# A change to a kernel

A Trainium2 kernel in Tile. Each change is traced through the code before it is run; then its result is given, and at the end why.

## The inputs

From the reference program:

~~~python
D_MODEL = 1024
BATCH = 1
SEQ = 256
DEPTH = 1
HEAD_DIM = 64
ROT_DIM = HEAD_DIM // 4
ROPE_THETA = 500000.0
NORM_EPS = 1e-6
NSA_HEADS = 8
NSA_KV_GROUPS = 2
NSA_GROUP_SIZE = NSA_HEADS // NSA_KV_GROUPS
CMP_BLOCK = 32
CMP_STRIDE = 16
SEL_BLOCK = 64
SEL_TOPN = 16
WINDOW = 512
NSA_Q_CHUNK = 32
MOBA_HEADS = 8
MOBA_BLOCK = 256
MOBA_TOPK = 3
MOBA_Q_CHUNK = 16
D_FF = 4 * D_MODEL
NSA_WIDTH = NSA_HEADS * HEAD_DIM
KV_WIDTH = NSA_KV_GROUPS * HEAD_DIM
MOBA_WIDTH = MOBA_HEADS * HEAD_DIM
OFF_KV = NSA_WIDTH
OFF_GN = OFF_KV + 6 * KV_WIDTH
OFF_M = OFF_GN + 3 * NSA_HEADS
OFF_GM = OFF_M + 3 * MOBA_WIDTH
IN_WIDTH = OFF_GM + 2 * D_MODEL
kernel_name = "hybrid_nsa_moba_gated_block"
_drawn_inputs = setup_inputs
def setup_inputs(seed: int = 0) -> dict:
    key = jax.random.key(seed)
    ks = jax.random.split(key, 17)
    f32 = jnp.float32
    def nrm(k, shape, fan_in):
        return jax.random.normal(k, shape, f32) * (fan_in ** -0.5)
    def gain(k, shape):
        return 1.0 + 0.01 * jax.random.normal(k, shape, f32)
    L = DEPTH
    return {
        "x": jax.random.normal(ks[0], (BATCH, SEQ, D_MODEL), f32),
        "norm1_g": gain(ks[1], (L, D_MODEL)),
        "w_in": nrm(ks[2], (L, D_MODEL, IN_WIDTH), D_MODEL),
        "cmp_pe_k": 0.02 * jax.random.normal(ks[3], (L, CMP_BLOCK, HEAD_DIM), f32),
        "cmp_pe_v": 0.02 * jax.random.normal(ks[4], (L, CMP_BLOCK, HEAD_DIM), f32),
        "cmp_k_w1": nrm(ks[5], (L, CMP_BLOCK * HEAD_DIM, HEAD_DIM), CMP_BLOCK * HEAD_DIM),
        "cmp_k_w2": nrm(ks[6], (L, HEAD_DIM, HEAD_DIM), HEAD_DIM),
        "cmp_v_w1": nrm(ks[7], (L, CMP_BLOCK * HEAD_DIM, HEAD_DIM), CMP_BLOCK * HEAD_DIM),
        "cmp_v_w2": nrm(ks[8], (L, HEAD_DIM, HEAD_DIM), HEAD_DIM),
        "w_up_nsa": nrm(ks[9], (L, NSA_WIDTH, D_MODEL), NSA_WIDTH),
        "w_up_moba": nrm(ks[10], (L, MOBA_WIDTH, D_MODEL), MOBA_WIDTH),
        "w_out": nrm(ks[11], (L, D_MODEL, D_MODEL), D_MODEL),
        "norm2_g": gain(ks[12], (L, D_MODEL)),
        "w_ff1": nrm(ks[13], (L, D_MODEL, D_FF), D_MODEL),
        "w_ff2": nrm(ks[14], (L, D_FF, D_MODEL), D_FF),
        "norm_f_g": gain(ks[15], (D_MODEL,)),
    }
def setup_inputs(seed=0):
    import zlib
    import numpy as np
    out = dict(_drawn_inputs(seed))
    spreads = {}
    factors = {'norm1_g': 8.0, 'cmp_pe_k': 24.138, 'cmp_pe_v': 64.0, 'norm2_g': 32.715, 'norm_f_g': 32.15}
    for name, (base, spread) in spreads.items():
        noise = np.random.default_rng([zlib.crc32(name.encode()), seed]).standard_normal(out[name].shape)
        drawn = base * np.exp(spread * noise) if base else spread * noise
        out[name] = __import__('jax').numpy.asarray(drawn.astype(out[name].dtype))
    for name, factor in factors.items():
        out[name] = (out[name] * factor).astype(out[name].dtype)
    return out
~~~

## The kernel

This version passes the check below. Parts that the changes do not touch are left out, as marked.

~~~python
from contextlib import ExitStack
import concourse.bass as bass
import concourse.tile as tile
from concourse import mybir
from concourse._compat import with_exitstack
from concourse.masks import make_identity
F32 = mybir.dt.float32
F32R = mybir.dt.float32r
AF = mybir.ActivationFunctionType
ALU = mybir.AluOpType
AX = mybir.AxisListType.X
NEG = -3.0e38
NWARM = 14
EPS = 1e-6
NCMP = 15
NSEVEN = 14
CHUNKS = (
    [(s, i, n) for i in range(2) for s, n in (("kva", 1536), ("kvb", 1632))]
    + [(s, i, 2048) for s in ("q", "qm", "km", "vm") for i in range(2)]
    + [("gm", i, 2048) for i in range(8)]
    + [("upn", i, 2048) for i in range(2)]
    + [("upm", i, 2048) for i in range(2)]
# ... lines 23 to 27 left out
NCH = len(CHUNKS)
C_Q, C_QM, C_KM, C_VM, C_GM, C_UPN, C_UPM, C_WOUT, C_FF = (
    4, 6, 8, 10, 12, 20, 22, 24, 28)
K_MASK, K_COS, K_SIN, K_CMP, K_BDK, K_BDV, K_N = 0, 128, 160, 192, 222, 252, 380
S_PE, S_W2, S_N = 0, 32, 160
@with_exitstack
def hybrid_layer(ctx: ExitStack, tc: tile.TileContext, gxd, xr, w, w1c, small, const, gf, out):
    nc = tc.nc
    act, dve, pool, pe = nc.scalar, nc.vector, nc.gpsimd, nc.tensor
    PS = bass.MemoryType.PSUM
    wp = ctx.enter_context(tc.tile_pool(name="wp", bufs=3))
    cp = ctx.enter_context(tc.tile_pool(name="cp", bufs=1))
    ps = ctx.enter_context(tc.tile_pool(name="ps", bufs=1, space=PS))
    at_stack = ExitStack()
    ap_ = at_stack.enter_context(tc.tile_pool(name="att", bufs=1))
    early_stack = ExitStack()
    ps_e = early_stack.enter_context(tc.tile_pool(name="ps_e", bufs=1, space=PS))
    ctx.enter_context(tc.manual_schedule())
    def bank(tag, name):
        return ps.tile([128, 512], F32, name=name, tag=tag)
    turn = {"acc": ["acc0", "acc1"], "tp": ["tp", "yb"]}
    def next_bank(kind):
        t = turn[kind]
        t.append(t.pop(0))
        return bank(t[-1], kind)
    def acc_tile():
        return next_bank("acc")
    def tp_tile():
        return next_bank("tp")
    pools = {}
    def s_tile(x):
        if "s" not in pools:
            early_stack.close()
            pools["s"] = at_stack.enter_context(tc.tile_pool(name="ps_s", bufs=1, space=PS))
        return pools["s"].tile([128, 2, 512], F32, name="S" + "ab"[x])
    raw, hi, lo = {}, {}, {}
    def raw_tile(c):
        raw[c] = wp.tile([128, 2048], F32, name="raw", bufs=4)
    def load_part(c, i, parts, m=1, queue=nc.sync):
        sec, j, n = CHUNKS[c]
        a, b = i * n // parts, (i + m) * n // parts
        queue.dma_start(raw[c][:, a:b], w[sec][j, :, a:b])
    def load(n):
        if n < NCH:
            c = n ^ 1 if C_FF + 4 <= n < C_FF + 2 + 2 * NSEVEN else n
            raw_tile(c)
            load_part(c, 0, 1)
    def split(c, part, parts=2, which=""):
# ... lines 76 to 78 left out
        if c not in hi:
            hi[c] = wp.tile([128, 2048], F32R, name="whi")
            lo[c] = wp.tile([128, 2048], F32R, name="wlo")
        a, b = part * n // parts, (part + 1) * n // parts
        if which != "l":
            act.activation(hi[c][:, a:b], raw[c][:, a:b], AF.Copy)
        if which != "h":
            dve.tensor_tensor(lo[c][:, a:b], raw[c][:, a:b], hi[c][:, a:b].bitcast(F32),
                              op=ALU.subtract)
    ident = cp.tile([128, 128], F32, name="ident")
    mhalf = cp.tile([128, 4], F32, name="mhalf")
    ones = cp.tile([128, 2], F32, name="ones")
    sm = cp.tile([128, S_N], F32, name="sm")
    kc_ = cp.tile([128, K_N], F32, name="kc")
    kE = ap_.tile([128, 2, 16, 32], F32, name="kE")
    raw1 = ap_.tile([128, 64], F32, name="raw1")
    gsum = ap_.tile([128, 32], F32, name="gsum")
    bdk = ap_.tile([128, 32], F32, name="bdk")
    w1 = ap_.tile([128, 2, 16, 64], F32, name="w1", tag="w1")
    xsq = ap_.tile([128, 8, 256], F32, name="xsq", tag="early")
    gx = cp.tile([128, 16 + 2048], F32, name="gx")
    raw_tile(0)
    raw_tile(1)
    def x_part(a, b):
        c0, c1 = (16 + 256 * a if a else 0), 16 + 256 * b
        nc.sync.dma_start(gx[:, c0:c1], gxd[:, c0:c1])
# ... lines 105 to 123 left out
    one = nc.const_aps.tensor(1.0, [128, 160], F32)
    pe.matmul(warm[:, 0:160], one[:, 0:128], one, start=True, stop=True, skip_group_check=True)
    for _ in range(NWARM):
        pe.transpose(warm[:, 0:128], ident, ident)
    dve.tensor_reduce(gsum, ident.rearrange("p (g i) -> p i g", g=4), op=ALU.add, axis=AX)
    pool.memset(ones, 1.0)
    pool.memset(kE[:, :, :, 30:32], 0.0)
    pool.memset(bdk[:, 30:32], 0.0)
    xT = gx[:, 16:].rearrange("p (k q) -> p k q", k=8)
    load(3)
    load(4)
    load(5)
    nc.sync.dma_start(sm, small)
    nc.sync.dma_start(kc_, const)
    g1, g2 = gx[:, 0:8], gx[:, 8:16]
    pe_sb = sm[:, S_PE:S_PE + 32].rearrange("p (s l) -> p s l", s=2)
    w2 = sm[:, S_W2:S_W2 + 128]
    cmask = kc_[:, K_MASK:K_MASK + 128]
    cos = kc_[:, K_COS:K_COS + 32].rearrange("p (t d) -> p t d", t=2)
    sin = kc_[:, K_SIN:K_SIN + 32].rearrange("p (t d) -> p t d", t=2)
    cmpm = kc_[:, K_CMP:K_CMP + 30].rearrange("p (t i) -> p t i", t=2)
    def act_tiles(name):
        return [cp.tile([128, 2048 + e], F32R, name=name + n, tag="act" + n.upper())
                for n, e in (("h", 128), ("l", 16))]
    def act_views(tiles, o):
        return (a[:, o:o + 2048].rearrange("p (k q) -> p k q", k=8) for a in tiles)
    h_tiles = act_tiles("hT")
    hTh, hTl = act_views(h_tiles, 16)
    for kt in range(8):
        act.activation(hTh[:, kt, :], xT[:, kt, :], AF.Copy, scale=g1[:, kt:kt + 1])
        if kt == 0:
            hi[0] = wp.tile([128, 2048], F32R, name="whi")
            lo[0] = wp.tile([128, 2048], F32R, name="wlo")
            dve.tensor_copy(hi[0][:, 0:384], raw[0][:, 0:384])
            split(0, 0, 4, "l")
        dve.scalar_tensor_tensor(hTl[:, kt, :], xT[:, kt, :], g1[:, kt:kt + 1],
                                 hTh[:, kt, :].bitcast(F32), op0=ALU.mult, op1=ALU.subtract)
        if kt:
            split(kt // 4 * 2, kt % 4, 4)
        if kt < 4:
            split(1, kt, 4)
    stat = cp.tile([128, 8], F32, name="stat")
    rstd = cp.tile([128, 2], F32, name="rstd")
    rstd8 = cp.tile([128, 2], F32, name="rstd8")
    def row_squares(i):
        a = slice(2 * i, 2 * i + 2)
        act.activation(xsq[:, a], xT[:, a], AF.Square)
    def row_sums(a, b, n):
        dve.tensor_tensor(xsq[:, a:a + n], xsq[:, a:a + n], xsq[:, b:b + n], op=ALU.add)
    def row_norm():
        tp = tp_tile()
        for t in range(2):
            mm(tp[:, 2 * t:2 * t + 2], xsq[:, 0, t * 128:(t + 1) * 128], ones, True, True)
        dve.tensor_scalar(stat[:, 0:2], tp[:, 0:4:2], 1.0 / 1024, EPS, op0=ALU.mult, op1=ALU.add)
        pool.tensor_tensor(rstd, stat[:, 0:2], mhalf[:, 0:2], op=ALU.pow)
    ev = []
    def at(pos, f, *a):
        ev.append((pos, f, a))
    def run_slot(mms):
        n = len(mms)
        es = sorted(ev, key=lambda e: e[0])
        ev.clear()
        j = 0
# ... lines 187 to 194 left out
    def paired(v):
        return v.rearrange("p (a b) -> p b a", a=2)
    def tok(v, turned=False):
        return v.rearrange("p (m b a) -> p m a b" if turned else "p (m a b) -> p m a b",
                           a=2, b=128)
    def mm(o, l, r, start, stop):
        if len(r.shape) > len(o.shape):
            o = o.rearrange("p (b a) -> p b a", a=2)
        pe.matmul(o, l, r, start=start, stop=stop, skip_group_check=True)
    def mm3(o, lh, ll, rh, rl, first, last):
        return [lambda: mm(o, lh, rh, first, False),
                lambda: mm(o, lh, rl, False, False),
                lambda: mm(o, ll, rh, False, last)]
    def mm3_halves(o, lh, ll, rh, rl, first, last):
        r = mm3(o, lh, ll, rh, rl, first, last)[:int(first)]
        return r + [m for x in range(2)
                    for m in mm3(o[:, 256 * x:256 * x + 256], lh, ll,
                                 *(v[:, 128 * x:128 * x + 128] for v in (rh, rl)),
                                 first, last)[int(first):]]
    def xstat(c, n, accs, kts, ks=range(4), x=None, last=7):
        r = []
        xh, xl = x or (hTh, hTl)
        h, l = hi[c], lo[c]
        order = [(t, k) for t in range(2) for k in ks]
        if c < 6 or c == C_WOUT:
            order.sort(key=lambda e: e[1])
        for t, k in order:
            kt = kts[k]
            if True:
                lh, ll = (a[:, kt, t * 128:(t + 1) * 128] for a in (xh, xl))
                r += mm3(accs[t][:, :n], lh, ll, paired(h[:, k * n:(k + 1) * n]),
                         paired(l[:, k * n:(k + 1) * n]), kt == 0, kt == last)
        return r
    def wstat(o, c, off, nk, ncol, ah, al, ks=None, first=0, last=None):
        r = []
        last = nk - 1 if last is None else last
        for k in (range(nk) if ks is None else ks):
            a = k * ncol + off
            r += mm3(o, hi[c][:, a:a + 128], lo[c][:, a:a + 128], paired(ah[:, k, :]),
                     paired(al[:, k, :]), k == first, k == last)
        return r
    def split_events(c, hs, ls):
        for i in range(2):
            at(hs[i], split, c + 2, i, 2, "h")
        for i in range(2):
            if ls[i] <= 1:
                at(ls[i], split, c + 2, i, 2, "l")
        if ls[1] <= 1:
            at(max(ls) + 0.05, load, c + 6)
    def std_events(c):
        if c == C_QM + 1:
            split_events(c, (0.0, 0.51), (0.3, 0.52))
        elif c == C_VM + 1:
            split_events(c, (0.0, 0.06), (0.09, 0.6))
        elif 9 <= c < 20 and c % 2:
            split_events(c, (0.0, 0.07 if c == 13 else 0.06), (0.09, 0.46))
        elif 9 <= c < 20:
            split_events(c, (0.0, 0.45), (0.3, 0.8 if c > 10 else 0.92))
        else:
            split_events(c, (0.0, 0.45), (0.3, 0.46))
    kva = ap_.tile([128, 2, 128], F32, name="kva")
    kcd = ap_.tile([128, 2, 4, 2, 64], F32, name="kcd")
    kvb = ap_.tile([128, 2, 408], F32, name="kvb")
    vm = ap_.tile([128, 2, 512], F32, name="vm")
    tm = {"kva": kva, "kvb": kvb, "vm": vm}
    def evac_twice(t, acc):
        act.activation(kcd[:, t], acc[:, 0:256].rearrange("p (a d) -> p a d", a=4)[:, :, None, :]
                       .to_broadcast([128, 4, 2, 64]), AF.Copy, scale=rstd[:, t:t + 1])
    def q_scale():
        act.activation(rstd8, rstd, AF.Copy, scale=0.125)
        act.activation(stat[:, 4:6], rstd, AF.Copy, scale=0.5)
    def evac_tm(sec, t, acc, n):
        if sec == "kva":
            acc, n = acc[:, 256:384], 128
        r = rstd8 if sec in ("q", "qm") else rstd
        act.activation(tm[sec][:, t, :], acc[:, :n], AF.Copy, scale=r[:, t:t + 1])
    def rope(z, nh):
        v = z.rearrange("p t (h d) -> p t h d", d=64)
        b = lambda a: a[:, :, None, :].to_broadcast([128, 2, nh, a.shape[-1]])
        tb = ap_.tile([128, 2, 8, 16], F32, name="rope")[:, :, :nh, :]
        for o, i in ((0, 8), (8, 0)):
            dve.tensor_tensor(tb[:, :, :, o:o + 8], v[:, :, :, i:i + 8], b(sin[:, :, o:o + 8]),
                              op=ALU.mult)
        dve.tensor_tensor(v[:, :, :, 0:16], v[:, :, :, 0:16], b(cos), op=ALU.mult)
        dve.tensor_tensor(v[:, :, :, 0:16], v[:, :, :, 0:16], tb, op=ALU.add)
    def transp_heads(src, dst, *parts):
        turn_heads(src, *parts)
        turned_evac(dst, *parts)
    def turn_heads(src, *parts):
        tps = U["turned"] = [tp_tile() for _ in parts]
        for i, tp in zip(parts, tps):
            for j in range(2):
                for t in range(2):
                    pe.transpose(tp[:, j * 256 + t * 128:j * 256 + t * 128 + 128],
                                 src[:, t, (2 * i + j) * 128:(2 * i + j + 1) * 128], ident)
    def turned_evac(dst, *parts):
        for i, tp in zip(parts, U["turned"]):
            heads_evac(tp.rearrange("p (a q) -> p a q", a=2), dst, i)
    def heads_evac(v, dst, i):
        ps = slice(2 * i, 2 * i + 2)
        if not isinstance(dst, tuple):
            if i == 0:
                act.activation(dst[:, ps, :], v, AF.Copy)
            else:
                dve.tensor_copy(dst[:, ps, :], v)
            return
        split_evac(v, tuple(d[:, ps, :] for d in dst))
    def split_evac(v, dst):
        h, l = dst
        act.activation(h, v, AF.Copy)
        dve.tensor_tensor(l, v, h.bitcast(F32), op=ALU.subtract)
    def qk_tiles(name, n):
        return tuple(ap_.tile([128, n, 256], F32R, name=name + x) for x in "hl")
    def transp_k(src, dst):
        tp = tp_tile()
        for t in range(2):
            pe.transpose(tp[:, t * 128:(t + 1) * 128], src[:, t, :], ident)
        split_evac(tp[:, None, 0:256], dst)
    bdv = [ap_.tile([128, 4, 128], F32R, name="bdv" + x) for x in "hl"]
    bdv_sum = xsq[:, 0:2].rearrange("p a (g d) -> p (a g) d", d=128)
    gl = ap_.tile([128, 4, 30], F32, name="gl")
    gates = (ap_.tile([128, 56], F32, name="gates")[:, 0:48]
             .rearrange("p (b q t h) -> p b q t h", b=3, q=4, t=2))
    U = {}
    def cmp_gather():
        tps = [tp_tile() for _ in range(2)]
        for s, tp in enumerate(tps):
            for g in range(2):
                for t in range(2):
                    pe.transpose(tp[:, g * 256 + t * 128:g * 256 + t * 128 + 128],
                                 kcd[:, t, 2 * s + g].rearrange("p a d -> p (a d)"), ident)
            U["kc", s] = tp
    def gather_evac(s):
        tp = U["kc", s]
        for l2 in range(2):
            p0 = l2 * 64
            v = tp[p0:p0 + 64, l2:]
            v = bass.AP(tensor=v.tensor, offset=v.offset,
                        ap=[list(v.ap[0]), [256, 2], [2, 16], [16, 15]])
            o = kE[p0:p0 + 64, s, :, 0:30].rearrange("p l (g i) -> p g l i", g=2)
            dve.tensor_tensor(
                o, v, pe_sb[p0:p0 + 64, s, None, :, None].to_broadcast([64, 2, 16, 15]),
                op=ALU.add)
    def cmp_mlp1():
        tp = tp_tile()
        for l in range(16):
            for s in range(2):
                g = 64 * s + 32 * (l % 2)
                mm(tp[g:g + 32, 0:64], kE[:, s, l, :], w1[:, s, l, :], l < 2, l >= 14)
        act.activation(raw1, tp[:, 0:64], AF.Copy)
    def cmp_sum():
        tp = tp_tile()
        for s in range(2):
            r = slice(s * 64, (s + 1) * 64)
            mm(tp[r, 0:30], raw1[r, :], gsum[r, 0:30], True, True)
        act.activation(gl[:, 0], tp[:, 0:30], AF.Copy)
        dve.tensor_tensor(gl[:, 1], gl[:, 0], gl[:, 0], op=ALU.mult)
        dve.tensor_scalar(gl[:, 1], gl[:, 1], 0.044715, 1.0, op0=ALU.mult, op1=ALU.add)
        dve.tensor_tensor(gl[:, 1], gl[:, 1], gl[:, 0], op=ALU.mult)
        act.activation(gl[:, 2], gl[:, 1], AF.Tanh, scale=0.7978845608028654)
        dve.scalar_tensor_tensor(gl[:, 3], gl[:, 2], 1.0, gl[:, 0], op0=ALU.add, op1=ALU.mult)
    def cmp_mlp2():
        tk = tp_tile()
        mm(tk[:, 0:30], w2[0:64, :], gl[0:64, 3, :], True, True)
        groups = [slice(g * 32, g * 32 + 30) for g in range(4)]
        for r in groups:
            mm(tk[r, 128:256], gl[64:128, 3, :], w2[64:128, :], True, True)
        dve.tensor_tensor(bdk[:, 0:30], tk[:, 0:30], kc_[:, K_BDK:K_BDK + 30], op=ALU.mult)
        for g, r in enumerate(groups):
            dve.tensor_tensor(bdv_sum[r, g, :], tk[r, 128:256], kc_[r, K_BDV:K_BDV + 128],
                              op=ALU.mult)
    def bdv_high():
        act.activation(bdv[0], bdv_sum, AF.Copy)
    def bdv_low():
        dve.tensor_tensor(bdv[1], bdv_sum, bdv[0].bitcast(F32), op=ALU.subtract)
    def gate_evac():
        for t in range(2):
            g = kvb[:, t, 384:408].rearrange("p (b q h) -> p b q h", b=3, q=4)
            act.activation(gates[:, :, :, t, :], g, AF.Tanh, scale=0.5)
        f = gates.rearrange("p b q t h -> p (b q t h)")
        dve.tensor_scalar(f, f, 1.0, 0.5, op0=ALU.add, op1=ALU.mult)
    qT = ap_.tile([128, 4, 256], F32, name="qT", tag="qT")
    qrT, qmT, kmT = (qk_tiles(n, 4) for n in ("qr", "qm", "km"))
    kswT = qk_tiles("ksw", 2)
    pcs = ap_.tile([128, 2, 4, 32], F32, name="pcs")
    pool.memset(pcs[:, :, :, 30:32], 0.0)
    st4 = (ap_.tile([128, 112], F32, name="st4")[:, 0:64]
           .rearrange("p (a b h) -> p a b h", a=4, h=2))
    def cmp_scores():
        tp = ps_e.tile([128, 512], F32, name="kvbacc0")
        for p in range(4):
            mm(tp[32 * p:32 * p + 32, 0:256], bdk, qT[:, p, :], True, True)
        act.activation(kva.rearrange("p t d -> p (t d)"), tp[:, 0:256], AF.Copy)
    def cmp_softmax():
        tp = ps_e.tile([128, 512], F32, name="kvbacc1")
        for t in range(2):
            pe.transpose(tp[:, t * 128:(t + 1) * 128], kva[:, t, :], ident)
        s4 = tp[:, 0:256].rearrange("p (b x) -> p b x", x=32)[:, :, 0:30]
        s4 = s4.rearrange("p b (h i) -> p b h i", h=2)
        s = (pcs.rearrange("p t q x -> p (t q) x")[:, :, 0:30]
             .rearrange("p b (h i) -> p b h i", h=2))
        for t in range(2):
            b = slice(4 * t, 4 * t + 4)
            dve.tensor_tensor(s[:, b], s4[:, b],
                              cmpm[:, t, None, None, :].to_broadcast([128, 4, 2, NCMP]), op=ALU.add)
        each = lambda a: st4[:, a, :, :, None].to_broadcast([128, 8, 2, NCMP])
        dve.tensor_reduce(st4[:, 0], s, op=ALU.max, axis=AX)
        dve.tensor_scalar(st4[:, 0], st4[:, 0], -1.0e30, None, op0=ALU.max)
        dve.tensor_tensor(s, s, each(0), op=ALU.subtract)
        act.activation(s, s, AF.Exp)
        dve.tensor_reduce(st4[:, 1], s, op=ALU.add, axis=AX)
        dve.tensor_scalar(st4[:, 1], st4[:, 1], 1.0e-30, None, op0=ALU.max)
        dve.reciprocal(st4[:, 2], st4[:, 1])
        a, b = (st4[:, i].rearrange("p (t q) h -> p t q h", t=2) for i in (3, 2))
        dve.tensor_tensor(a, b, gates[:, 0].rearrange("p q t h -> p t q h"), op=ALU.mult)
        dve.tensor_tensor(s, s, each(3), op=ALU.mult)
    def cmp_probs_t():
        tp = tp_tile()
        for t in range(2):
            pe.transpose(tp[:, t * 128:(t + 1) * 128],
                         pcs[:, t].rearrange("p q x -> p (q x)"), ident)
        U["pcT"] = ap_.tile([128, 4, 256], F32R, name="pcT", tag="qT")[:, 0:2]
        split_evac(tp[:, 0:256], (U["pcT"][:, 0], U["pcT"][:, 1]))
    yTh, yTl = {}, {}
    def y_tiles(m, **kw):
        for y, x in ((yTh, "h"), (yTl, "l")):
            y[m] = ap_.tile([128, 4, 256], F32R, name=f"yT{x}{m}", **kw)
    y_tiles("n")
    PAIRS = [[("n", p, 1), ("n", p, 2)] for p in range(4)] + [
        [("m", p, 0), ("m", p + 1, 0)] for p in (0, 2)]
    def s_views(d, t):
        S = U[d]["S"][1 - t]
        n = 128 + 128 * t
        return S[:, :, 0:2 * n].rearrange("p j (x k) -> p j x k", x=2)
    def d_scores(d):
        U[d] = {"S": [s_tile(x) for x in range(2)], "P": ap_.tile([128, 4, 384], F32, name="P"),
                "st": ap_.tile([128, 4, 8], F32, name="ust", bufs=2)}
        rows = [slice(j * 64, (j + 1) * 64) for j in range(2)]
        kind, p, _ = PAIRS[d][0]
        if kind == "n":
            for t, n in ((1, 256), (0, 128)):
                S = s_views(d, t)
                for i, (a, b_) in enumerate(((0, 0), (0, 1), (1, 0))):
                    for j, r in enumerate(rows):
                        mm(S[:, j], qrT[a][r, p, t * 128:(t + 1) * 128], kswT[b_][r, :, 0:n],
                           i == 0, i == 2)
            return
        for x in range(2):
            for i, (a, b_) in enumerate(((0, 0), (0, 1), (1, 0))):
                for t, n in ((1, 256), (0, 128)):
                    for j, r in enumerate(rows):
                        mm(s_views(d, t)[:, j, x], qmT[a][r, p + x, t * 128:(t + 1) * 128],
                           kmT[b_][r, p + x, 0:n], i == 0, i == 2)
    def d_max(d):
        st = U[d]["st"]
        for t in (1, 0):
            S = s_views(d, t)
            v = S[:, :, :, 128 * t:128 * t + 128]
            dve.tensor_tensor(v, v, cmask[:, None, None, :].to_broadcast([128, 2, 2, 128]),
                              op=ALU.add)
            o = st[:, 1, 4 * t:4 * t + 4].rearrange("p (x j) -> p j x", x=2)
            dve.tensor_reduce(o, S, op=ALU.max, axis=AX, negate=True)
    def d_exp(d, t):
        S, st, P = s_views(d, t), U[d]["st"], U[d]["P"]
        a, b = ((0, 128), (128, 384))[t]
        for x in range(2):
            for j in range(2):
                i = t * 4 + 2 * x + j
                act.activation(P[:, 2 * x + j, a:b], S[:, j, x], AF.Exp,
                               bias=st[:, 1, i:i + 1], accum_out=st[:, 2, i:i + 1])
    def d_norm(d):
        st, P = U[d]["st"], U[d]["P"]
        dve.tensor_scalar(st[:, 2], st[:, 2], 1.0e-30, None, op0=ALU.max)
        dve.reciprocal(st[:, 3], st[:, 2])
        kind, p, _ = PAIRS[d][0]
        if kind == "n":
            v = st[:, 3].rearrange("p (t x h) -> p x t h", t=2, x=2)
            dve.tensor_tensor(v, v, gates[:, 1:3, p], op=ALU.mult)
        for t, a, c in ((0, 0, 128), (1, 128, 384)):
            v = P[:, :, a:c]
            dve.tensor_tensor(v, v, st[:, 3, 4 * t:4 * t + 4, None].to_broadcast([128, 4, c - a]),
                              op=ALU.mult)
    def d_turn(d):
        S, P = U[d]["S"], U[d]["P"]
        U[d]["PT"] = ap_.tile([128, 4, 384], F32, name="PT")
        for t, cs in ((1, (128, 256)), (0, (0,))):
            T = s_views(d, t)
            for j in range(2):
                for x in range(2):
                    for c in cs:
                        o = c % 256 if t == 0 else c - 128
                        pe.transpose(T[:, j, x, o:o + 128], P[:, 2 * x + j, c:c + 128], ident)
        if d == 0:
            U["y"] = bank("yb", "yb").rearrange("p (a q) -> p a q", a=2)
    def d_turned(d):
        v = U[d]["PT"].rearrange("p (x j) k -> p j x k", x=2)
        act.activation(v[:, :, :, 128:384], s_views(d, 1), AF.Copy)
        dve.tensor_copy(v[:, :, :, 0:128], s_views(d, 0))
    def d_trans(d):
        d_turn(d)
        d_turned(d)
    def d_cmp(d):
        kind, p, _ = PAIRS[d][0]
        if kind == "n":
            for m in mm3(U["y"][:, p % 2], bdv[0][:, p], bdv[1][:, p], U["pcT"][:, 0],
                         U["pcT"][:, 1], True, False):
                m()
    def d_pv(d):
        PT = U[d]["PT"]
        for x, (kind, p, b) in enumerate(PAIRS[d]):
            y = U["y"][:, p % 2]
            for t, n0 in ((0, 0), (1, 128)):
                for j in range(2):
# ... lines 508 to 511 left out
                    rhs = PT[:, 2 * x + j, 0:256] if t == 0 else PT[:, 2 * x + j, 256:384]
                    mm(y[j * 64:(j + 1) * 64, n0:256], v, rhs,
                       t == 0 and kind == "m", t == 1 and (kind == "m" or b == 2))
    def d_yevac(d):
        kind, p, _ = PAIRS[d][0]
        n = 1 if kind == "n" else 2
        y = U["y"][:, p % 2:p % 2 + n]
        if kind not in yTh:
            y_tiles(kind, tag="qtm", bufs=2)
        h, l = yTh[kind][:, p:p + n, :], yTl[kind][:, p:p + n, :]
        act.activation(h, y, AF.Copy)
        dve.tensor_tensor(l, y, h.bitcast(F32), op=ALU.subtract)
    def unit_events(s):
        d = (s - 9) // 2
# ... lines 526 to 548 left out
    second = [ps_e.tile([128, 512], F32, name=f"kvbacc{t}") for t in range(2)]
# ... lines 550 to 585 left out
    run_slot(xstat(3, 408, second, range(4, 8)))
    groups = [("q", C_Q), ("qm", C_QM), ("km", C_KM), ("vm", C_VM)]
    n = 512
    for sec, c0 in groups:
        if sec in ("q", "qm", "km"):
            tm[sec] = ap_.tile([128, 2, 512], F32, name="qtm", bufs=2)
        if sec == "q":
            accs = [ps_e.tile([128, 512], F32, name=f"{sec}acc{t}") for t in range(2)]
        else:
            accs = [acc_tile(), acc_tile()]
        for i in range(2):
            c = c0 + i
            if c == 4:
                at(0.0, pool.memset, bdv_sum, 0.0)
                for t in range(2):
                    at(0.0, evac_tm, "kvb", t, second[t], 408)
# ... lines 602 to 646 left out
            run_slot(xstat(c, n, accs, range(4 * i, 4 * i + 4)))
    def two_blocks(c, ah, al, late=8, whole=None):
        if late < 8:
            outs = [acc_tile()[:, 0:256] for _ in range(2)]
            whole = None
            order = [range(late), range(late, 8)]
        else:
# ... lines 654 to 661 left out
    sgs = [ap_.tile([128, 2, 1024], F32, name="sga", tag="early")]
    def gm_tanh(g, t, acc):
        if g == 2 and t == 0:
            sgs.append(ap_.tile([128, 2, 1024], F32, name="sgb", tag="w1"))
        v = sgs[g // 2][:, t, 512 * (g % 2):512 * (g % 2) + 512]
        act.activation(v, acc, AF.Tanh, scale=stat[:, 4 + t:5 + t])
# ... lines 668 to 685 left out
    def up_views(i, t):
        return [v[:, t, 512 * i:512 * i + 512] for v in sgs]
    def upn_evac(i, t, acc):
        v = up_views(i, t)[0]
        dve.scalar_tensor_tensor(v, v, 1.0, acc, op0=ALU.add, op1=ALU.mult)
    def upm_evac(i, t, acc):
        va, vb = up_views(i, t)
        dve.scalar_tensor_tensor(vb, vb, 1.0, acc, op0=ALU.add, op1=ALU.mult)
        dve.tensor_tensor(va, va, vb, op=ALU.add)
    def mix_turn(i):
        T = U["mix", i] = s_tile(i)
        for x in range(2):
            for m in range(2):
                for t in range(2):
                    a = (4 * i + 2 * x + m) * 128
                    pe.transpose(T[:, x, m * 256 + t * 128:m * 256 + t * 128 + 128],
                                 sgs[0][:, t, a:a + 128], ident)
    def mix_views(i, x):
        k = 4 * i + 2 * x
        return [U["mix", i][:, x]] + [v[:, k:k + 2].rearrange("p k q -> p (k q)")
                                      for v in (mxh, mxl)]
    def mix_high(i, x):
        T, h, _ = mix_views(i, x)
        act.activation(h, T, AF.Copy, scale=0.5)
    def mix_low(i, x):
        T, h, l = mix_views(i, x)
        dve.scalar_tensor_tensor(l, T, 0.5, h.bitcast(F32), op0=ALU.mult, op1=ALU.subtract)
    for sec, c0, kind, evac in (("upn", C_UPN, "n", upn_evac), ("upm", C_UPM, "m", upm_evac)):
        for i in range(2):
# ... lines 715 to 734 left out
    FB = {}
    xg = gx[:, 16:].rearrange("p (t d) -> p t d", t=2)
    def open_ff():
        at_stack.close()
        FB["p"] = ctx.enter_context(tc.tile_pool(name="ff", bufs=1))
        FB["o"] = ctx.enter_context(tc.tile_pool(name="ps_o", bufs=1, space=PS))
        p = FB["p"]
        p.tile([128, 96], F32, name="gap")
        FB["h2h"] = p.tile([128, 8, 256], F32R, name="h2h")
        FB["h2l"] = p.tile([128, 8, 256], F32R, name="h2l")
        p.tile([128, 16], F32, name="gap2")
        FB["gfb"] = p.tile([128, 1024], F32, name="gfb")
        FB["x1"] = p.tile([128, 2, 1024], F32, name="x1")
        FB["scr"] = p.tile([128, 1024], F32, name="fscr")
        FB["fst"] = p.tile([128, 64], F32, name="fst")
    def gamma_rows(j):
        r = slice(32 * j, 32 * j + 32)
        pool.dma_start(FB["gfb"][r], gf[None, :].to_broadcast([32, 1024]))
    def x1_add(h, t, acc):
        x, v = (a[:, t, 512 * h:512 * h + 512] for a in (xg, FB["x1"]))
        for s in (slice(0, 256), slice(256, 512)) if h and t else (slice(0, 512),):
            dve.tensor_tensor(v[:, s], x[:, s], acc[:, s], op=ALU.add)
    def x1_turn(h):
        for k2 in (2 * h, 2 * h + 1):
            T = U["x1T", k2] = o_bank(k2).rearrange("p (m q) -> p m q", m=2)
            for m in range(2):
                for t in range(2):
                    a = (2 * k2 + m) * 128
                    pe.transpose(T[:, m, t * 128:(t + 1) * 128], FB["x1"][:, t, a:a + 128], ident)
    def h2_high(h):
        for k in range(4 * h, 4 * h + 4):
            act.activation(FB["h2h"][:, k, :], U["x1T", k // 2][:, k % 2], AF.Copy,
                           scale=g2[:, k:k + 1])
    def h2_low(h):
        for k in range(4 * h, 4 * h + 4):
            dve.scalar_tensor_tensor(FB["h2l"][:, k, :], U["x1T", k // 2][:, k % 2],
                                     g2[:, k:k + 1], FB["h2h"][:, k, :].bitcast(F32),
                                     op0=ALU.mult, op1=ALU.subtract)
    def lo_late(pos, c):
        for k in range(2):
            at(pos, split, c + 2, k, 2, "l")
        at(pos + 0.01, load, c + 6)
    def o_bank(k):
        return FB["o"].tile([128, 512], F32, name=f"o{k}")
# ... lines 779 to 811 left out
        run_slot(xstat(c, 512, accs, range(4 * (i % 2), 4 * (i % 2) + 4), x=(mxh, mxl)))
    A = {}
    def squares(i, outs, whole):
        r = FB["p"].tile([128, 2, 256], F32, name="ur", bufs=2)
        aq = FB["p"].tile([128, 8, 128], F32, name="aq", bufs=2)
        A[i] = [aq]
        if whole is None:
            for m in range(2):
                act.activation(r[:, m], outs[m], AF.Relu)
        else:
            act.activation(r.rearrange("p a q -> p (a q)"), whole, AF.Relu)
        act.activation(aq[:, 0:4].rearrange("p (m a) b -> p m a b", a=2),
                       tok(r.rearrange("p m q -> p (m q)"), True), AF.Square)
    def act_parts(i, which):
        a, b = (1, 8) if i < NSEVEN else (0, 4)
        aq = A[i][0]
        if which == "h":
            if i == 0:
                FB["p"].tile([128, 64], F32, name="gap3")
            if i == 15:
                A[i] += [FB["p"].tile([128, 4, 128], F32R, name=n + "z", tag=n, bufs=2)
                         for n in ("sh", "sl")]
            else:
                A[i] += [FB["p"].tile([128, 7, 128], F32R, name=n, bufs=2) for n in ("ah", "al")]
            act.activation(A[i][1][:, 0:b - a], aq[:, a:b], AF.Copy)
        else:
            dve.tensor_tensor(A[i][2][:, 0:b - a], aq[:, a:b], A[i][1][:, 0:b - a].bitcast(F32),
                              op=ALU.subtract)
    def rstd2():
        fst = FB["fst"]
        for t in range(2):
            act.activation(FB["scr"], FB["x1"][:, t, :], AF.Square, accum_out=fst[:, t:t + 1])
        dve.tensor_scalar(fst[:, 2:4], fst[:, 0:2], 1.0 / 1024, EPS, op0=ALU.mult, op1=ALU.add)
        dve.reciprocal(fst[:, 4:6], fst[:, 2:4])
        dve.tensor_scalar(fst[:, 6:7], fst[:, 5:6], 1.0 / 32, None, op0=ALU.mult)
    W, singles = {}, {}
    def seven(c):
        return c < NCH and CHUNKS[c][0] == "ff2" and CHUNKS[c][1] < NSEVEN
    def sums(c):
        b = raw[c].rearrange("p (b n) -> p b n", b=4)
        T = W[c]
        aq = A[CHUNKS[c][1]][0]
        dve.tensor_tensor(T[:, 0], b[:, 1], b[:, 0], op=ALU.add)
        dve.tensor_tensor(aq[:, 4:6], aq[:, 1:3], aq[:, 0, None, :].to_broadcast([128, 2, 128]),
                          op=ALU.subtract)
        dve.tensor_tensor(T[:, 2], b[:, 3], T[:, 0], op=ALU.add)
        dve.tensor_tensor(aq[:, 6], aq[:, 1], aq[:, 5], op=ALU.add)
        dve.tensor_tensor(T[:, 3], b[:, 2], T[:, 2], op=ALU.add)
        dve.tensor_tensor(aq[:, 7], aq[:, 3], aq[:, 6], op=ALU.subtract)
    def wt_tile(shape, dtype, name, i):
        if i % 3 == 2:
            return cp.tile(shape, dtype, name=name + "c", tag="actH")
        return FB["p"].tile(shape, dtype, name=name, tag="wt", bufs=2)
    def sum_load(i):
        if i < NSEVEN:
            T = W[C_FF + 3 + 2 * i] = wt_tile([128, 4, 512], F32, "wt", i)
            pool.dma_start(T[:, 1], w["ff2"][i, :, 1536:2048])
            pool.dma_start(T[:, 1], w["ff2"][i, :, 0:512], accum_op=ALU.add)
    def w_singles(c, which):
        v = raw[c][:, 512:2048]
        if which == "h":
            singles[c] = [FB["p"].tile([128, 1536], F32R, name=n, tag=n, bufs=2)
                          for n in ("sh", "sl")]
            act.activation(singles[c][0], v, AF.Copy)
        else:
            dve.tensor_tensor(singles[c][1], v, singles[c][0].bitcast(F32), op=ALU.subtract)
    def w_parts(c, which):
        v = W[c].rearrange("p b n -> p (b n)")
        if which == "h":
            hi[c] = wp.tile([128, 2048], F32R, name="whi")
            lo[c] = wp.tile([128, 2048], F32R, name="wlo")
            act.activation(hi[c], v, AF.Copy)
        else:
            dve.tensor_tensor(lo[c], v, hi[c].bitcast(F32), op=ALU.subtract)
    SEVEN = (("1", 0, 0), ("7", 3, 4), ("5", 4, 3), ("6", 5, 5), ("2", 2, 1), ("3", 6, 2),
             ("4", 1, 6))
    P = {}
    def seven_mms(i, c):
        r = []
        _, ah, al = A[i]
        last = i == NSEVEN - 1
        for name, ka, kb in (SEVEN[k] for k in ((0, 3, 2, 1, 4, 5, 6) if last else range(7))):
            if kb < 3:
                h, l = (paired(x[:, kb * 512:(kb + 1) * 512]) for x in singles[c])
            else:
                h, l = (paired(x[c][:, (kb - 3) * 512:(kb - 2) * 512]) for x in (hi, lo))
            f = mm3_halves if name == SEVEN[-1][0] and not last else mm3
            r += f(P[name], ah[:, ka], al[:, ka], h, l, i == 0, last)
        return r
    def combine(step):
# ... lines 902 to 904 left out
        def into(t, s, y):
            dve.scalar_tensor_tensor(x1[:, t, s], y, fst[:, 4 + t:5 + t], x1[:, t, s],
                                     op0=ALU.mult, op1=ALU.add)
        if step == 0:
            act.activation(u, P["6"], AF.Copy)
            into(1, lo_, P["1"])
            dve.tensor_tensor(u, P["1"], u, op=ALU.subtract)
        elif step == 1:
            dve.scalar_tensor_tensor(v, u, -1.0, P["5"], op0=ALU.mult, op1=ALU.subtract)
            dve.tensor_tensor(u, u, P["7"], op=ALU.add)
            into(0, lo_, u)
        else:
            into(1, hi_, v)
            dve.tensor_tensor(v, v, P["7"], op=ALU.subtract)
            into(0, hi_, v)
    PARTS = {0: [(0, 0, 512), (0, 512, 512)], 1: [(1, 0, 512), (1, 512, 512)]}
    LAST = [(1, 512, 256), (1, 768, 256)]
    order = PARTS[0] + PARTS[1]
    ops = {}
    def ff2_mms(i, c, p):
        t, c0, n = p
        _, ah, al = A[i]
        r = []
        for k in range(2):
            a = ((1, 0), (2, 3))[k][c0 // 512] * 512
            b = slice(c0 % 512 // 2, (c0 % 512 + n) // 2)
            h, l = (paired(x[c][:, a:a + 512])[:, b] for x in (hi, lo))
            r += mm3(ops[p][:, 0:n], ah[:, 2 * k + t], al[:, 2 * k + t], h, l,
                     k == 0 and p == order[1] and i == NSEVEN,
                     k == 1 and i == 15)
        return r
    def slot_events(c):
        if seven(c + 2):
            if c + 2 == C_FF + 3:
                at(0.1, w_singles, c + 2, "h")
                at(0.12, sums, c + 2)
                at(0.15, w_parts, c + 2, "h")
                at(0.2, w_singles, c + 2, "l")
                at(0.3, load, c + 6)
                at(0.35, w_parts, c + 2, "l")
                at(0.36, sum_load, 3)
            else:
                at(0.01, w_parts, c + 2, "h")
                at(0.1, w_parts, c + 2, "l")
                at(0.11, sum_load, CHUNKS[c + 2][1] + 3)
                at(0.4, act_parts, CHUNKS[c + 2][1], "h")
                at(0.6, act_parts, CHUNKS[c + 2][1], "l")
        elif c + 2 < NCH - 1:
            if c == C_FF + 2:
                at(0.03, act_parts, 0, "h")
                at(0.07, act_parts, 0, "l")
            if c < C_FF + 2:
                if c == C_FF:
                    at(0.05, split, c + 2, 0, 2, "h")
                    at(0.06, split, c + 2, 0, 2, "l")
                    at(0.3, split, c + 2, 1, 2, "h")
                    at(0.31, split, c + 2, 1, 2, "l")
                else:
                    at(0.05, split, c + 2, 0, 1, "h")
                    at(0.46, split, c + 2, 0, 1, "l")
                at(0.51, load, c + 6)
            else:
                if seven(c + 3):
                    at(0.05, w_singles, c + 3, "h")
                    at(0.06, sums, c + 3)
                    at(0.3, w_singles, c + 3, "l")
                    at(0.31, load, c + 6)
                at(0.08, split, c + 2, 0, 1, "h")
                at(0.46, split, c + 2, 0, 1, "l")
                at(0.51, load, c + 6 + seven(c + 3))
        if c == NCH - 4:
            hi[c + 3], lo[c + 3] = (wt_tile([128, 2048], F32R, n, i)
                                    for n, i in (("whz", 14), ("wlz", 15)))
            at(0.55, split, c + 3, 0, 1)
        if c == NCH - 5:
            at(0.75, act_parts, 14, "h")
            at(0.76, act_parts, 14, "l")
    fst, x1, scr = None, None, None
    for i in range(3):
        sum_load(i)
    for c in range(C_FF, NCH - 2):
        sec, i, _ = CHUNKS[c]
        if c == C_FF:
            at(0.01, x1_add, 1, 1, accs[1])
            at(0.2, x1_turn, 1)
            at(0.21, h2_high, 1)
            at(0.22, h2_low, 1)
        slot_events(c)
        for f, a in prev:
            at(0.02, f, *a)
        prev = []
        if sec == "ff1":
            if i == 0:
                turn["acc"] = ["acc1", "tp"]
            elif i == 1:
                turn["acc"] = ["yb"]
            mms, outs, whole = two_blocks(c, FB["h2h"], FB["h2l"], 8 if i else 4)
            turn["acc"] = ["acc0"]
            run_slot(mms)
            prev = [(squares, (i, outs, whole))]
        elif i < NSEVEN:
            if i == 0:
                P.update({n: o_bank(k) for k, n in enumerate("1756")})
# ... lines 1008 to 1024 left out
    def final_a(p, j):
# ... lines 1026 to 1029 left out
        if p == LAST[1]:
            act.activation(scr[:, s], y, AF.Square, scale=fst[:, 6:7], accum_out=last_sum)
            return
        dve.scalar_tensor_tensor(x, y, fst[:, 4 + t:5 + t], x1[:, t, s], op0=ALU.mult,
                                 op1=ALU.add)
        if p == LAST[0]:
            dve.tensor_tensor_reduce(scr[:, s], x, x, 1.0 / 1024, 0.0, ALU.mult, ALU.add,
                                     st[:, j:j + 1])
            two_sums(1)
        else:
            act.activation(scr[:, s], x, AF.Square, scale=1.0 / 32, accum_out=st[:, j:j + 1])
        dve.tensor_tensor(xg[:, t, s], x, FB["gfb"][:, s], op=ALU.mult)
    def two_sums(t):
        st = fst[:, 8 + 6 * t:14 + 6 * t]
        dve.scalar_tensor_tensor(st[:, 3:4], st[:, 0:1], EPS, st[:, 1:2], op0=ALU.add,
                                 op1=ALU.add)
    def final_pow(t):
        st = fst[:, 8 + 6 * t:14 + 6 * t]
        if t:
            act.activation(st[:, 5:6], last_sum, AF.Sqrt, bias=st[:, 3:4])
            dve.reciprocal(st[:, 4:5], st[:, 5:6])
        else:
            pool.tensor_tensor(st[:, 4:5], st[:, 3:4], mhalf[:, 0:1], op=ALU.pow)
    def final_b(t, parts):
        st = fst[:, 8 + 6 * t:14 + 6 * t]
        rows = out[t * 128:(t + 1) * 128, :]
        sends = []
        for a, b, eng in parts:
# ... lines 1058 to 1060 left out
            elif t and a >= 768:
                dve.scalar_tensor_tensor(v, ops[LAST[1]][:, 0:256], st[:, 4:5], v, op0=ALU.mult,
                                         op1=ALU.mult)
            else:
                dve.tensor_scalar(v, v, st[:, 4:5], None, op0=ALU.mult)
            sends.append((nc.scalar if eng == 2 else nc.sync, rows[:, a:b], v))
            if eng < 2:
# ... lines 1068 to 1070 left out
    def last_gamma():
        act.activation(xg[:, 1, 768:1024], FB["gfb"][:, 768:1024], AF.Copy, scale=fst[:, 5:6])
        act.activation(fst[:, 7:8], fst[:, 3:4], AF.Sqrt)
    def first_part():
        dve.scalar_tensor_tensor(ops[LAST[1]][:, 0:256], x1[:, 1, 768:1024], fst[:, 3:4],
                                 whole[:, 256:512], op0=ALU.mult, op1=ALU.add)
    last_sum = o_bank(0)[:, 0:1]
    at(0.0, last_gamma)
# ... lines 1079 to 1092 left out
def _blocks(a, rows, cols):
    R, C = a.shape
    a = a.reshape(R // rows, rows // 128, 128, C // cols, cols)
    a = a.transpose(3, 0, 2, 1, 4)
    return a.reshape(-1, 128, rows // 128 * cols)
def _halves(a, n):
    s = a.shape
    return a.reshape(-1, n // 2, 2).swapaxes(1, 2).reshape(s)
def _layout(np, inp):
# ... lines 1102 to 1133 left out
    cols = [np.asarray(inp[n])[0].reshape(16, 128).T for n in ("cmp_pe_k", "cmp_pe_v")]
    w2 = np.concatenate([np.asarray(inp[n])[0] for n in ("cmp_k_w2", "cmp_v_w2")], 0)
    cols += [w2, w2]
    small = np.concatenate(cols, 1)
    t = np.arange(256)
    inv = (500000.0 ** (-np.arange(0, 16, 2) / 16.0)).astype(f)
    ang = (t.astype(f)[:, None] * inv[None, :]).astype(np.float64)
    cos, sin = np.cos(ang).astype(f), np.sin(ang).astype(f)
    rows = lambda a: a.reshape(2, 128, -1).transpose(1, 0, 2).reshape(128, -1)
    r = np.arange(128)
    con = np.zeros((128, K_N), f)
    con[:, K_MASK:K_MASK + 128] = np.where(r[None, :] <= r[:, None], 0.0, NEG)
    con[:, K_COS:K_COS + 32] = rows(np.concatenate([cos, cos], 1))
    con[:, K_SIN:K_SIN + 32] = rows(np.concatenate([-sin, sin], 1))
    end = np.arange(NCMP) * 16 + 31
    con[:, K_CMP:K_CMP + 30] = rows(np.where(end[None, :] <= t[:, None], 0.0, NEG).astype(f))
    con[:, K_BDK:K_BDK + 30] = 0.5 * (r[:, None] // 64 == np.arange(30)[None, :] // 15)
    con[:, K_BDV:K_BDV + 128] = 0.5 * (r[:, None] % 32 // 15 == r[None, :] // 64)
    return ({k: c(v) for k, v in d.items()}, c(w1), c(small), con,
            c(np.asarray(inp["norm_f_g"])), c(gx),
            c(rows(np.asarray(inp["x"])[0])))
def kernel(**inputs):
# ... lines 1156 to 1161 left out
    def ext(name, a):
        arrays[f"in_{name}_dram"] = a
        return nc.dram_tensor(f"in_{name}_dram", a.shape, F32, kind="ExternalInput").ap()
    aps = {k: ext(k, v) for k, v in w.items()}
    args = [ext("gx", gx), ext("xr", xr), aps, ext("w1", w1), ext("small", small), ext("const", con), ext("gf", gf)]
    out = nc.dram_tensor("out_0_dram", (256, 1024), F32, kind="ExternalOutput").ap()
# ... lines 1168 to 1172 left out
~~~

## The check

Each version is built for the chip and then run in the instruction-level simulator with its race detector on. The run must end, and the outputs must be finite and agree with the reference within bounds. A version can fail by a data race, a semaphore race, a deadlock, NaN or inf, wrong values, a read of memory that it has not written, or a refusal by the build. The simulator fills memory that was never written with NaN and refuses most reads of bytes that still belong to an earlier tile. Tile gives a tile its slot at its first write; tiles of one tag take their slots in the order in which the code first writes them, while other ready work may be reordered; a deadlock over slots is found when the kernel is built.

## Change 1, to the kernel above

~~~diff
--- before.py
+++ after.py
@@ -312,7 +312,8 @@
         split_evac(tp[:, None, 0:256], dst)
     bdv = [ap_.tile([128, 4, 128], F32R, name="bdv" + x) for x in "hl"]
     bdv_sum = xsq[:, 0:2].rearrange("p a (g d) -> p (a g) d", d=128)
-    gl = ap_.tile([128, 4, 30], F32, name="gl")
+    gl4 = ap_.tile([128, 4, 32], F32, name="gl4")
+    pool.memset(gl4[:, :, 30:32], 0.0)
     gates = (ap_.tile([128, 56], F32, name="gates")[:, 0:48]
              .rearrange("p (b q t h) -> p b q t h", b=3, q=4, t=2))
     U = {}
@@ -347,18 +348,19 @@
         for s in range(2):
             r = slice(s * 64, (s + 1) * 64)
             mm(tp[r, 0:30], raw1[r, :], gsum[r, 0:30], True, True)
+        gl = pcs[:, 0, 0:3, 0:30]
         act.activation(gl[:, 0], tp[:, 0:30], AF.Copy)
         dve.tensor_tensor(gl[:, 1], gl[:, 0], gl[:, 0], op=ALU.mult)
         dve.tensor_scalar(gl[:, 1], gl[:, 1], 0.044715, 1.0, op0=ALU.mult, op1=ALU.add)
         dve.tensor_tensor(gl[:, 1], gl[:, 1], gl[:, 0], op=ALU.mult)
         act.activation(gl[:, 2], gl[:, 1], AF.Tanh, scale=0.7978845608028654)
-        dve.scalar_tensor_tensor(gl[:, 3], gl[:, 2], 1.0, gl[:, 0], op0=ALU.add, op1=ALU.mult)
+        each = lambda i: gl[:, i, None, :].to_broadcast([128, 4, 30])
+        dve.scalar_tensor_tensor(gl4[:, :, 0:30], each(2), 1.0, each(0), op0=ALU.add, op1=ALU.mult)
     def cmp_mlp2():
         tk = tp_tile()
-        mm(tk[:, 0:30], w2[0:64, :], gl[0:64, 3, :], True, True)
+        mm(tk[:, 0:30], w2[0:64, :], gl4[0:64, 0, 0:30], True, True)
         groups = [slice(g * 32, g * 32 + 30) for g in range(4)]
-        for r in groups:
-            mm(tk[r, 128:256], gl[64:128, 3, :], w2[64:128, :], True, True)
+        mm(tk[:, 128:256], gl4[64:128].rearrange("p g i -> p (g i)"), w2[64:128, :], True, True)
         dve.tensor_tensor(bdk[:, 0:30], tk[:, 0:30], kc_[:, K_BDK:K_BDK + 30], op=ALU.mult)
         for g, r in enumerate(groups):
             dve.tensor_tensor(bdv_sum[r, g, :], tk[r, 128:256], kc_[r, K_BDV:K_BDV + 128],
@@ -847,17 +849,19 @@
     W, singles = {}, {}
     def seven(c):
         return c < NCH and CHUNKS[c][0] == "ff2" and CHUNKS[c][1] < NSEVEN
-    def sums(c):
+    def sums(c, part=3):
         b = raw[c].rearrange("p (b n) -> p b n", b=4)
         T = W[c]
         aq = A[CHUNKS[c][1]][0]
-        dve.tensor_tensor(T[:, 0], b[:, 1], b[:, 0], op=ALU.add)
-        dve.tensor_tensor(aq[:, 4:6], aq[:, 1:3], aq[:, 0, None, :].to_broadcast([128, 2, 128]),
-                          op=ALU.subtract)
-        dve.tensor_tensor(T[:, 2], b[:, 3], T[:, 0], op=ALU.add)
-        dve.tensor_tensor(aq[:, 6], aq[:, 1], aq[:, 5], op=ALU.add)
-        dve.tensor_tensor(T[:, 3], b[:, 2], T[:, 2], op=ALU.add)
-        dve.tensor_tensor(aq[:, 7], aq[:, 3], aq[:, 6], op=ALU.subtract)
+        if part & 1:
+            dve.tensor_tensor(T[:, 0], b[:, 1], b[:, 0], op=ALU.add)
+            dve.tensor_tensor(aq[:, 4:6], aq[:, 1:3], aq[:, 0, None, :].to_broadcast([128, 2, 128]),
+                              op=ALU.subtract)
+        if part & 2:
+            dve.tensor_tensor(T[:, 2], b[:, 3], T[:, 0], op=ALU.add)
+            dve.tensor_tensor(aq[:, 6], aq[:, 1], aq[:, 5], op=ALU.add)
+            dve.tensor_tensor(T[:, 3], b[:, 2], T[:, 2], op=ALU.add)
+            dve.tensor_tensor(aq[:, 7], aq[:, 3], aq[:, 6], op=ALU.subtract)
     def wt_tile(shape, dtype, name, i):
         if i % 3 == 2:
             return cp.tile(shape, dtype, name=name + "c", tag="actH")
@@ -966,7 +970,8 @@
             else:
                 if seven(c + 3):
                     at(0.05, w_singles, c + 3, "h")
-                    at(0.06, sums, c + 3)
+                    at(0.06, sums, c + 3, 1)
+                    at(0.075, sums, c + 3, 2)
                     at(0.3, w_singles, c + 3, "l")
                     at(0.31, load, c + 6)
                 at(0.08, split, c + 2, 0, 1, "h")
~~~

### Trace

1. The diff, hunk by hunk.
- Hunk 1: `gl` [128,4,30] becomes `gl4` [128,4,32] F32 in pool `att`, with a new GpSimd memset of `gl4[:, :, 30:32]`.
- Hunk 2a (`cmp_sum`): the three scratch rows move into `pcs[:, 0, 0:3, 0:30]`. The last DVE instruction writes four copies into `gl4[:, :, 0:30]` from broadcast inputs.
- Hunk 2b (`cmp_mlp2`): the K matmul reads `gl4[0:64, 0, 0:30]`. Four V matmuls become one, with stationary [64,128] and output `tk[:, 128:256]`, in bank `tp` or `yb`.
- Hunk 3: `sums` gains `part`, with bits 1 and 2.
- Hunk 4: one event at 0.06 becomes two, at 0.06 and 0.075.

2. `gl4` and its memset. The size goes from 480 to 512 bytes per partition, too small for a space sum. The destination is SBUF, so GpSimd may write it. The memset is the first write and claims the slot of tag `gl4`, which has one tile, so no slot wait can form. Its Pool neighbours are the memsets of `kE`, `bdk` and `pcs`; none reads what another writes. Columns 30:32 come from this memset and columns 0:30 from `cmp_sum`, so all 128 columns have a writer before `cmp_mlp2`.

3. Is `pcs` bound when `cmp_sum` runs? `pcs = ap_.tile(...)` stands below the definition of `cmp_sum`, but above every `run_slot` call printed. Lines 105 to 123 precede `cmp_sum`'s definition and cannot call it. The closure therefore finds the name.

4. The scratch in `pcs`. The view has shape [128,3,30], at element offsets 0, 32 and 64.
- `gl[:, 0]` is written by the ACT copy of `tp[:, 0:30]`, whose 128 partitions come from the two matmuls s=0 and s=1.
- `gl[:, 1]` is written by the first DVE multiply.
- `gl[:, 2]` is written by Tanh.

Each is written before it is read. Index 3 is no longer used, which matches `0:3`. Columns 30:32 stay untouched, so the zeros of `pool.memset(pcs[:, :, :, 30:32], 0.0)` survive for the transpose in `cmp_probs_t`.

5. Can `cmp_softmax` overwrite the scratch while it is live, or keep its leftovers? It writes `s[:, b]`, all eight blocks at columns 0:30, from `s4 + cmpm`, without reading old contents. The leftovers are thus replaced in full. Its data comes by the chain last `scalar_tensor_tensor` → `gl4` → matmul `tk[:, 0:30]` → `bdk` → `cmp_scores` → `kva` → transposes → `s4`. The write to `pcs` therefore lies behind the last scratch read through real data dependencies, and both accesses are also on one tracked tile. The event positions (lines 550 to 646) are left out, but that chain forces `cmp_sum` ahead of `cmp_softmax` in the passing order.

6. The broadcast instruction. `each(i)` is [128,4,30] with steps (partition, 0, 1): two free dimensions, like the output with steps (32, 1). The zero step is on inputs only, so every output element is named once. Both SBUF inputs start at partition 0. The hang described in the Trainium skill, "VectorE: DVE Perf Modes", needs two SBUF inputs starting in different quadrants, which is not the case here. That page also warns that a same-engine read-after-write needs a semaphore; row 0 and row 2 come from ACT, and Tile tracks both edges. The value (tanh+1)·x is the old `gl[:, 3]`, now held four times.

7. The K matmul. The moving operand `gl4[0:64, 0, 0:30]` is [64,30] from partition 0, matching `w2[0:64, :]`. The data is the same as before.

8. The fused V matmul. `gl4[64:128]` rearranged `(g i)` is contiguous, 4·32 = 128 columns, giving stationary [64,128]. The moving operand `w2[64:128, :]` is [64,128] from the same partition 64. Output row m = 32g+i:
- m=0 is g=0, i=0
- m=61 is g=1, i=29
- m=125 is g=3, i=29
- rows 30, 31, 62, 63, 94, 95, 126, 127 are zero

The readers take `slice(g*32, g*32+30)`, that is 0:30, 32:62, 64:94 and 96:126, exactly the rows the old loop wrote. `start=True, stop=True` overwrites. It clears written-bits over the bank but leaves data, so `tk[:, 0:30]` stays readable, and nothing accumulates in `tk` afterwards.

9. Do the two matmuls collide in the bank? The K matmul uses array rows 0 to 63 and the V matmul rows 64 to 127. Both write `tk` on all four quadrants, at disjoint columns. The Trainium skill, "PSUM — Partial Sum Buffer", states that TensorE writes from different row tiles of one tiling mode into one bank and quadrant raise a collision. Before, the K matmul had a 64×128 tile and the next instruction a 64-row tile with 30 output columns, which fits a 32-column tile: a different shape. Now both are 64 rows by 128 columns, adjacent on the PE queue, at row positions 0 and 64. They are the two row tiles of one mode.

10. Does anything separate them? The V matmul reads `gl4` and `w2`, both ready when the K matmul issues. The printed order is K matmul, V matmul, then the DVE reads, so no reader of `tk` sits between them. Their columns 0:30 and 128:256 are disjoint, and two TensorE instructions under Tile get queue order only. The Trainium skill, "TensorE: Matmul & The Clock Gate", says matmuls start and end in order but run concurrently on distinct row groups. Order is therefore not exclusion. The passing code handles this case elsewhere: `d_scores` puts `rows[j]` into `S[:, j]`, separate banks, and `cmp_sum` puts its row halves on different quadrants. The old neighbour with rows 64 to 127 also shared bank and quadrant 0 with the K matmul and passed, so the finding depends on the tile shape now being equal.

11. `sums`. The default `part=3` keeps the call at 0.12 unchanged. Part 1 at 0.06 writes `T[:, 0]` and `aq[:, 4:6]`; part 2 at 0.075 reads them. The events of this branch sort as 0.05, 0.06, 0.075, 0.08, 0.3, 0.31. Only matmuls of the slot can fall between the parts. `load(c + 6)` at 0.31 still follows the last `raw` read. The consumers `w_parts` and `act_parts` run in the next slot. `run_slot` is partly left out. The arithmetic is identical.

12. Weighing. Steps 2 to 8 and 11 close: every byte has a writer, the values match and no slot cycle appears. One fault stays open, the same-mode row-tile pair writing one bank on all quadrants with nothing between them. It arises on every schedule, early in the run. The doubt is that the earlier, differently shaped pair passed, so the check may tolerate this pair as well, or may refuse it at build time. The forecast is a PSUM bank conflict between the two matmuls of `cmp_mlp2`.

Verdict before the run: it fails with a data race (chance of passing: 42 in 100).

### Result

The version failed with a data race.

~~~text
PsumBankConflict: PSUM bank conflict (core 0): PE WRITE(tp_520) and the earlier PE WRITE(tp_520) both use PSUM bank 3, partitions 0-31, and nothing orders them: the earlier instruction is PE instruction #209 and engine PE is only synchronized with PE instructions through #194. PSUM collision: two Tensor Engine matmuls from different row tiles (stationary operands at SBUF partitions 0 and 64, tiling mode 64x128) write the same PSUM bank quadrant (partitions 0-127 and 0-127) without ordering. The PE array runs different row tiles of one tiling mode concurrently; on trn2 this is NRT error 1004 (PSUM_COLLISION) at 4 or more fp32 columns per matmul and silently wrong sums at 1-2 columns.
Prior Instruction I-521 :  PE Matmult wait:S[DVE_49]>=55 out=[dt.float32@tp_520_set:[[512, 128], [1, 30]]] in=[dt.float32@gl4_193_set:[[128, 64], [1, 30]], dt.float32@sm_75_set+32:[[160, 64], [1, 128]]] start_tensor_calc=True stop_tensor_calc=True tile_size=(64, 128) tile_position=(0, 0) 
Current Instruction I-522 :  PE Matmult out=[dt.float32@tp_520_set+128:[[512, 128], [1, 128]]] in=[dt.float32@sm_75_set+10272:[[160, 64], [1, 128]], dt.float32@gl4_193_set+8192:[[128, 64], [1, 128]]] start_tensor_calc=True stop_tensor_calc=True tile_size=(64, 128) tile_position=(64, 0)  update:S[PE_49]+=5
~~~

## Trying a fix

Steps 9 and 10 found this: I-521 is the K matmul (SBUF partition 0) and I-522 the fused V matmul (partition 64). Both have tile size 64x128 and write `tp_520` in bank 3, unordered. They need separate banks; `kvbacc0` is free until `cmp_scores`.

~~~diff
--- before.py
+++ after.py
@@ -359,8 +359,9 @@
     def cmp_mlp2():
         tk = tp_tile()
-        mm(tk[:, 0:30], w2[0:64, :], gl4[0:64, 0, 0:30], True, True)
+        kb = ps_e.tile([128, 512], F32, name="kvbacc0")
+        mm(kb[:, 0:30], w2[0:64, :], gl4[0:64, 0, 0:30], True, True)
         groups = [slice(g * 32, g * 32 + 30) for g in range(4)]
         mm(tk[:, 128:256], gl4[64:128].rearrange("p g i -> p (g i)"), w2[64:128, :], True, True)
-        dve.tensor_tensor(bdk[:, 0:30], tk[:, 0:30], kc_[:, K_BDK:K_BDK + 30], op=ALU.mult)
+        dve.tensor_tensor(bdk[:, 0:30], kb[:, 0:30], kc_[:, K_BDK:K_BDK + 30], op=ALU.mult)
         for g, r in enumerate(groups):
             dve.tensor_tensor(bdv_sum[r, g, :], tk[r, 128:256], kc_[r, K_BDV:K_BDV + 128],
~~~

The two row tiles now write separate banks. Tag `kvbacc0` adds no PSUM and leaves the `tp`/`yb` turn unchanged. Its new tile needs the `second[0]` evacuation first and must precede `cmp_scores`; the `bdv_sum` memset and the `bdk` dependency point to that order, though the event lines are left out. The remaining risks are a slot deadlock if that order is different and a later fault that the stopped run hid. Chance of passing: 88 in 100.

The patched version passed the check.

The patched version passed, though it was not run on a chip. Separate banks cure the fault, and the fused V matmul stays whole. The price is that the K matmul now needs `second[0]` evacuated as well as its own data. "`kvbacc0` is free until `cmp_scores`" leaves out that earlier use and guesses at left-out event lines; the run shows only that this order works. "They need separate banks" is stricter than the rule: an ordering between the two writes would also have served. No other printed place needs mending.

## Why change 1 failed

The rule that decides the case comes from the message and from the PSUM page that step 9 cites, which agree: different row tiles of one tiling mode must not write one bank and quadrant without ordering. In the passing kernel the four V matmuls had 30 stationary columns each, and the different tiling mode likely protected them. A chip would be harmed too: with outputs of 30 and 128 fp32 columns, both at least 4, that page gives an error (not run on a chip).

The trace in hindsight. The forecast was right, and steps 9 and 10 decided it. Step 11 is false where it says that only matmuls can fall between the parts: in the slot with `c == C_FF + 2`, where the layout implied by `W[C_FF + 3 + 2 * i]` makes `seven(c + 3)` true, `at(0.07, act_parts, 0, "l")` falls between 0.06 and 0.075. Its list of positions also omits 0.03, 0.07, 0.46 and 0.51. The slip is harmless, since that event works on the tiles of `A[0]` and the two parts on the `aq` tile of `A[1]`. The result settles both doubts of step 12: the check does not tolerate the equal-shaped pair, and the build did not refuse it. Step 3 holds on the printed lines, since nothing is left out between `def cmp_sum` and the line that makes `pcs`; steps 5 and 11 rested on left-out event positions and `run_slot`. The patched version keeps the scratch in `pcs` and the split of `sums` unchanged and passes. The trace named no second fault.

To carry over. When a change fuses or widens matmuls whose stationary operands start at different SBUF partitions, recompute each tile size and position. If matmuls that no wait orders become different row tiles of one tiling mode, check that they write different PSUM banks or quadrants, since disjoint columns do not separate them.
